# A change to a kernel

A Trainium2 kernel in raw Bass. Each change is traced through the code before it is run; then its result is given, and at the end why.

## The inputs

From the reference program:

~~~python
D_MODEL = 1024
BATCH = 1
SEQ = 1024
DEPTH = 1
DEC_BATCH = 8
DEC_SEQ = 8
PAST_LEN = 8192
PAGE_SIZE = 128
EPS = 1e-6
MIX_WIDTH = D_MODEL
POOL_WIDTH = MIX_WIDTH // 2
POOL_WINDOWS = (2, 4, 8, 16)
POOL_GROUPS = len(POOL_WINDOWS)
POOL_GROUP = POOL_WIDTH // POOL_GROUPS
POOL_MAX_WIN = max(POOL_WINDOWS)
GLA_HEADS = 4
GLA_V_WIDTH = MIX_WIDTH - POOL_WIDTH
GLA_QK_WIDTH = GLA_V_WIDTH // 2
GLA_DK = GLA_QK_WIDTH // GLA_HEADS
GLA_DV = GLA_V_WIDTH // GLA_HEADS
GLA_LOWRANK = 16
GLA_GATE_NORM = 16.0
GLA_CHUNK = 32
IN_WIDTH = POOL_WIDTH + 2 * GLA_QK_WIDTH + 2 * GLA_V_WIDTH + GLA_LOWRANK
N_EXPERT_GROUPS = 4
EXPERTS_PER_GROUP = 4
N_EXPERTS = N_EXPERT_GROUPS * EXPERTS_PER_GROUP
EXPERT_TOP_K = 2
D_EXPERT = D_MODEL // 2
kernel_name = "hymba_pool_gla_hiermoe_step"
_drawn_inputs = setup_inputs
def setup_inputs(seed: int = 0) -> dict:
    key = jax.random.key(seed)
    ks = jax.random.split(key, 24)
    f32 = jnp.float32
    def nrm(k, shape, scale):
        return jax.random.normal(k, shape, f32) * scale
    return {
        "x_prompt": nrm(ks[0], (BATCH, SEQ, D_MODEL), 1.0),
        "x_sample": nrm(ks[1], (DEC_BATCH, DEC_SEQ, D_MODEL), 1.0),
        "state_pool": nrm(ks[2], (DEPTH, DEC_BATCH, POOL_MAX_WIN - 1, POOL_WIDTH), 1.0),
        "state_gla": nrm(ks[3], (DEPTH, DEC_BATCH, GLA_HEADS, GLA_DK, GLA_DV), 0.5),
        "norm1_g": 1.0 + nrm(ks[4], (DEPTH, D_MODEL), 0.05),
        "w_in": nrm(ks[5], (DEPTH, D_MODEL, IN_WIDTH), D_MODEL ** -0.5),
        "w_gk2": nrm(ks[6], (DEPTH, GLA_LOWRANK, GLA_QK_WIDTH), GLA_LOWRANK ** -0.5),
        "b_gk": nrm(ks[7], (DEPTH, GLA_QK_WIDTH), 0.1),
        "w_pool": nrm(ks[8], (DEPTH, POOL_GROUPS, POOL_GROUP, POOL_GROUP), POOL_GROUP ** -0.5),
        "pool_scale": 1.0 + nrm(ks[9], (DEPTH, POOL_WIDTH), 0.1),
        "gla_norm_g": 1.0 + nrm(ks[10], (DEPTH, GLA_DV), 0.05),
        "w_out": nrm(ks[11], (DEPTH, MIX_WIDTH, D_MODEL), MIX_WIDTH ** -0.5),
        "norm2_g": 1.0 + nrm(ks[12], (DEPTH, D_MODEL), 0.05),
        "w_router_group": nrm(ks[13], (DEPTH, D_MODEL, N_EXPERT_GROUPS), D_MODEL ** -0.5),
        "b_router_group": nrm(ks[14], (DEPTH, N_EXPERT_GROUPS), 0.01),
        "w_router_expert": nrm(ks[15], (DEPTH, D_MODEL, N_EXPERTS), D_MODEL ** -0.5),
        "b_router_expert": nrm(ks[16], (DEPTH, N_EXPERTS), 0.01),
        "w_gate": nrm(ks[17], (DEPTH, N_EXPERTS, D_MODEL, D_EXPERT), D_MODEL ** -0.5),
        "w_up": nrm(ks[18], (DEPTH, N_EXPERTS, D_MODEL, D_EXPERT), D_MODEL ** -0.5),
        "w_down": nrm(ks[19], (DEPTH, N_EXPERTS, D_EXPERT, D_MODEL), D_EXPERT ** -0.5),
        "final_g": 1.0 + nrm(ks[20], (D_MODEL,), 0.05),
    }
def setup_inputs(seed=0):
    import zlib
    import numpy as np
    out = dict(_drawn_inputs(seed))
    spreads = {}
    factors = {'b_router_group': 3.231, 'b_router_expert': 7.606}
    for name, (base, spread) in spreads.items():
        noise = np.random.default_rng([zlib.crc32(name.encode()), seed]).standard_normal(out[name].shape)
        drawn = base * np.exp(spread * noise) if base else spread * noise
        out[name] = __import__('jax').numpy.asarray(drawn.astype(out[name].dtype))
    for name, factor in factors.items():
        out[name] = (out[name] * factor).astype(out[name].dtype)
    return out
~~~

## The kernel

This version passes the check below. Parts that the changes do not touch are left out, as marked.

~~~python
from contextlib import ExitStack
import concourse.bass as bass
from concourse import mybir
from concourse.alu_op_type import AluOpType as ALU
F32 = mybir.dt.float32
F32R = mybir.dt.float32r
BF16 = mybir.dt.bfloat16
I32 = mybir.dt.int32
ACT = mybir.ActivationFunctionType
AX = mybir.AxisListType
P = 128
D = 1024
KC = D // P
SEQ = 1024
DEC_B, DEC_T = 8, 8
NS = DEC_B * DEC_T
N = SEQ + NS
# ... lines 18 to 28 left out
HEADS = 4
DK, DV = 64, 128
LR = 16
NG, NE = 4, 16
DE = 512
EPS = 1e-6
GATE = 16.0
CLAMP = 80.0 * GATE
SB = 32
W = 160
W2 = W - P
assert 4 * W2 == P
PARTS = 6
CW = D // 4
FAR = float(4 * N)
ROUNDS = -(-N // W)
def program(nc, A, O):
    C_U, C_Q, C_K, C_V, C_G, C_L = 0, 512, 768, 1024, 1536, 2048
    w_in = A["w_in"].rearrange("l (k p) n -> p (l k) n", p=P)
    w_out = A["w_out"].rearrange("l (k p) n -> p (l k) n", p=P)
    x_rows = [A["x_prompt"][0, i * P:(i + 1) * P, :] for i in range(TT - 1)]
    x_rows.append(A["x_sample"].rearrange("a t d -> (a t) d"))
    h2_dram = nc.dram_tensor("h2_rows", [N, D], F32).ap()
    sums_dram = nc.dram_tensor("sums", [N, D], F32).ap()
    with ExitStack() as whole:
        def sb(name, shape, dt=F32, ctx=whole):
            return ctx.enter_context(nc.sbuf_tensor(name, shape, dt))
        def sem(name):
            return whole.enter_context(nc.semaphore(name))
        bank = [whole.enter_context(nc.psum_tensor(f"bank{i}", [P, 512], F32)) for i in range(8)]
        ident = sb("ident", [P, P])
        onesf = sb("onesf", [P, P])
        eps_c = sb("eps_c", [P, 1])
        rank_m = sb("rank_m", [P, NE * TT])
        table = sb("table", [P, NE, TT, PARTS], BF16)
        iota_w = sb("iota_w", [P, 2 * P])
        steps = sb("steps", [1, 1], I32)
        once = sb("once", [P, 1])
        x1 = sb("x1", [P, TT, D])
# ... lines 68 to 70 left out
        gT = sb("gT", [P, HEADS, N])
        S0 = sb("S0", [P, DEC_B, 2, DV])
        Sp = sb("Sp", [P, 2, DV])
        ring = sb("ring", [P, 4, KC, 256])
        s_w = [sem(f"s_w{j}") for j in range(4)]
        b1_all(nc, A, O, S0, Sp, s_w, halves, sb, sem, bank, ident, onesf, eps_c, uT, gT, ring, x1, w_in, w_out, x_rows,
               (C_U, C_Q, C_K, C_V, C_G, C_L))
        wdn = sb("wdn", [P, 2, 2048])
# ... lines 79 to 85 stand in the diff
    POOL_AT = U_W - U_P
    scratch = x1[:, :, :].rearrange("p a b -> p (a b)")
    hT = sb("hT", [P, KC, N], ctx=c1)
    qT = sb("qT", [P, 2, N], ctx=c1)
    kT = sb("kT", [P, 2, N], ctx=c1)
    bT = scratch[:, 5120:5120 + 2 * N].rearrange("p (a t) -> p a t", a=2)
    v = sb("v", [P, TT, 512], ctx=c1)
    lr_or_decay = sb("lr_or_decay", [P, N], ctx=c1)
    lrT = lr_or_decay
    X_AT = (0, 1, 2, 5, 6)
    xn = x1[:, 3:5, :]
    ssq = sb("ssq", [P, TT], ctx=c1)
    rstd = sb("rstd", [P, 2 * TT], ctx=c1)
    warm = sb("warm", [P, 1], ctx=c1)
    g1b = sb("g1b", [P, D], ctx=c1)
# ... lines 101 to 106 left out
    tmpa = sb("tmpa", [P, N], ctx=c1)
# ... lines 108 to 110 left out
    Pm = scratch[:, 8320:8832].rearrange("p (h t) -> p h t", h=HEADS)
# ... lines 112 to 114 left out
    qz = xn[:, 0, :].rearrange("p (w h t) -> p w h t", w=2, h=HEADS)
    KM = xn[0:NS, :, :].rearrange("p a (b d) -> p (a b) d", d=256)
    rs = scratch[:, 7808:8320]
    rmid = sb("rmid", [P, 2, SEQ // SB], ctx=c1)
    mask_p = sb("mask_p", [P, P], ctx=c1)
    mask_s = sb("mask_s", [NS, NS], ctx=c1)
    bmask = sb("bmask", [NS, DEC_B], ctx=c1)
    resets = sb("resets", [P, NS], ctx=c1)
# ... lines 123 to 183 left out
    def v_tokens(n, half):
        at = 8192 + (2048, 0, 1024)[n % 3] + 512 * half
# ... lines 186 to 203 left out
    def _(pool):
        nc.gpsimd.memset(wlr, 0.0).then_inc(s_pad, 1)
        nc.gpsimd.memset(wgk2[:], 0.0).then_inc(s_pad, 1)
        nc.gpsimd.memset(ident[:], 0.0).then_inc(s_gc, 1)
# ... lines 208 to 213 left out
        nc.gpsimd.memset(eps_c[:], EPS).then_inc(s_gc, 1)
# ... lines 215 to 238 left out
    def _(sp):
        def load_x(i):
            if i >= 5:
                sp.wait_ge(s_xn, i - 4)
            sp.dma_start(x1[0:ROWS[i], X_AT[i % 5], :], x_rows[i]).then_inc(s_x[i % 5], 16)
        def load_unit(n, src):
            sp.dma_start(ring[:, n % 4, :, :], src).then_inc(s_w[n % 4], 16)
        units = [C_K, C_Q, C_V, C_V + 256, C_U, C_U + 256, C_G, C_G + 256]
        load_x(0)
        sp.dma_start(g1b[:], A["norm1_g"].broadcast_to([P, D])).then_inc(s_g1, 16)
# ... lines 249 to 255 left out
        with nc.allow_non_contiguous_dma(reason="small vectors, one value a partition"):
            sp.dma_start(bgk[:], A["b_gk"].rearrange("l (a p) -> p (l a)", p=P)).then_inc(s_const, 16)
            sp.dma_start(pscale[:], A["pool_scale"].rearrange("l (a p) -> p (l a)", p=P)).then_inc(s_const, 16)
            sp.dma_start(gnorm[:], A["gla_norm_g"].rearrange("l p -> p l")).then_inc(s_const, 16)
        for j in range(4):
            sp.dma_start(wgk2[SB * j:SB * j + LR, :], A["w_gk2"][0]).then_inc(s_const, 16)
        sp.dma_start(wpool[:], A["w_pool"][0].rearrange("g c d -> c g d")).then_inc(s_const, 16)
        sp.dma_start(hist, A["state_pool"][0].rearrange("b t c -> (b t) c")).then_inc(s_const, 16)
        for u in range(1, 4):
            load_unit(u, w_in[:, :, units[u]:units[u] + 256])
        for b in range(DEC_B):
            sp.dma_start(O[4][0, b, 0:HIST - DEC_T, :], A["state_pool"][0, b, DEC_T:HIST, :]).then_inc(s_npo, 16)
        last = [index[("k", 1, 2)], index[("q", 1, 2)], index[("v", 0, 8)], index[("v", 0, 8)],
                index[("u", 1, 2)], index[("u", 3, 2)], index[("g", 1, 2)], index[("g", 3, 2)]]
        for n in range(4, 12):
            sp.wait_ge(s_grp, last[n - 4] + 1)
            if n < 8:
                load_unit(n, w_in[:, :, units[n]:units[n] + 256])
            if n == 6:
                for a in range(2):
                    sp.dma_start(S0[64 * a:64 * a + 64, :, :, :],
                                 A["state_gla"][0].rearrange("b (p a) k v -> a k b p v", a=2)[a]).then_inc(s_s0, 16)
# ... lines 278 to 280 left out
        sp.dma_start(O[2][0, 0], npP).then_inc(s_npo, 16)
        for b in range(DEC_B):
            sp.dma_start(O[4][0, b, HIST - DEC_T:HIST, :], npS[b * DEC_T:(b + 1) * DEC_T, :]).then_inc(s_npo, 16)
        sp.wait_ge(s_npo, 16 * (2 * DEC_B + 1))
    @blk.tensor
    def _(pe):
# ... lines 287 to 296 left out
        def group(kind, m, b):
# ... lines 298 to 318 left out
            elif kind == "q":
                tn = BLK[b][1]
                for k in range(KC):
                    pe.wait_ge(s_ql, KC * (b + 1) + k + 1)
                    whi, wlo = [q_weights(k, half)[:, m * P:(m + 1) * P] for half in range(2)]
# ... lines 324 to 329 left out
            elif kind == "v":
                r = ROWS[b]
                out = acc(n)[0:r, :]
                for k in range(KC):
# ... lines 334 to 336 left out
                    hi, lo = [v_tokens(2 * b + k // 4, half)[:, k % 4, 0:r] for half in range(2)]
# ... lines 338 to 342 left out
            else:
                t0, tn = BLK[b]
                c0 = (m % 2) * P
                for k in range(KC):
                    mm = nc.tensor.matmul(acc(n)[:, 0:tn], ring[:, u % 4, k, c0:c0 + P], hT[:, k, t0:t0 + tn],
# ... lines 348 to 367 left out
        for m in range(PG):
            t = nc.tensor.transpose(bank[0][:, m * P:m * P + DEC_B * HIST], hist[:, m * P:(m + 1) * P],
                                    ident[0:DEC_B * HIST, 0:DEC_B * HIST])
# ... lines 371 to 380 left out
        def attend_scores(c):
            T1, T2 = T1s[c % 2], T2s[c % 2]
            n = ROWS[c]
            if c >= 1:
                pe.wait_ge(s_pm, c)
                pe.wait_ge(s_khn, c)
# ... lines 387 to 402 stand in the diff
        def attend_out(c):
            n = ROWS[c]
            if c == TT - 1:
                pe.wait_ge(s_s0, 32)
            pe.wait_ge(s_pm, c + 1)
            pe.wait_ge(s_khn, c + 1)
# ... lines 409 to 411 left out
            for h in range(HEADS):
# ... lines 413 to 415 left out
                if c < TT - 1:
                    if c > 0:
                        o = nc.tensor.matmul(bank[2][:, h * P:h * P + n], Sp[:, p, :], qz[:, 1, h, 0:n],
                                             start=False, stop=True)
            if c == TT - 1:
                for b in range(DEC_B):
                    t0 = b * DEC_T
                    for p in range(2):
                        o = nc.tensor.matmul(
                            bank[2][:, 2 * p * P:2 * (p + 1) * P].rearrange("v (a t) -> v a t", a=2)[:, :, t0:t0 + DEC_T],
                            S0[:, b, p, :], qz[:, 1, 2 * p:2 * p + 2, t0:t0 + DEC_T], start=False, stop=True,
# ... lines 427 to 472 left out
    def _(act):
        def square(i):
            r = ROWS[i]
            act.wait_ge(s_x[i % 5], 16 * (i // 5 + 1))
            nc.scalar.activation(tmpa[0:r, 0:D], x1[0:r, X_AT[i % 5], :], ACT.Square, scale=D ** -0.5,
                                 accum_out=ssq[0:r, i:i + 1]).then_inc(s_ssq, 1)
            act.wait_ge(s_ssq, i + 1)
            nc.scalar.activation(rstd[0:r, TT + i:TT + i + 1], ssq[0:r, i:i + 1], ACT.Sqrt,
                                 bias=eps_c[0:r, :]).then_inc(s_rt, 1)
# ... lines 482 to 485 left out
        def evac(kind, m, b):
# ... lines 487 to 490 left out
            if kind == "lr":
                nc.scalar.copy(lrT[:, t0:t0 + tn], a[:, 0:tn]).then_inc(s_eva, 1)
            elif kind == "k":
                nc.scalar.copy(kT[:, m, t0:t0 + tn], a[:, 0:tn]).then_inc(s_eva, 1)
            elif kind == "q":
                nc.scalar.mul(qT[:, m, t0:t0 + tn], a[:, 0:tn], DK ** -0.5).then_inc(s_eva, 1)
            elif kind == "u":
                pn = min(tn, SEQ - t0)
                if pn == tn:
                    nc.scalar.copy(uT[:, m, U_P + t0:U_P + t0 + tn], a[:, 0:tn]).then_inc(s_eva, 1)
# ... lines 501 to 505 left out
            elif kind == "mix":
                nc.scalar.activation(uT[:, m, t0:t0 + tn], a[:, 0:tn], ACT.Copy,
                                     scale=pscale[:, m:m + 1]).then_inc(s_eva, 1)
# ... lines 509 to 521 left out
        for k in range(KC):
            nc.scalar.copy(q_weights(k, 0), ring[:, 1, k, :]).then_inc(s_qh, 1)
        def split_hi(k, src, hi, lo):
            nc.scalar.copy(hi, src).then_inc(s_qh, 1)
# ... lines 526 to 531 left out
        def v_tile_hi(n):
# ... lines 533 to 537 left out
            nc.scalar.copy(v_tokens(n, 0)[:, :, 0:r], hT[:, k0:k0 + 4, t0:t0 + r]).then_inc(s_th, 1)
        for m in range(2):
# ... lines 540 to 544 left out
            nc.scalar.activation(tmpa[:], tmpa[:], ACT.Exp, scale=-1.0).then_inc(s_a, 1)
            act.wait_ge(s_a, 2 * m + 2)
            nc.scalar.activation(tmpa[:], tmpa[:], ACT.Ln, bias=1.0).then_inc(s_za, 1)
# ... lines 548 to 558 left out
        for k in range(KC):
# ... lines 560 to 563 left out
            nc.scalar.copy(v_weights(k, 0).rearrange("p (u n) -> p u n", u=2), ring[:, 2:4, k, :]).then_inc(s_vh, 1)
# ... lines 565 to 577 left out
        def exps(c):
            n = ROWS[c]
            T1, T2 = T1s[c % 2], T2s[c % 2]
            act.wait_ge(s_args, c + 1)
            if c < TT - 1:
                nc.scalar.activation(T1.rearrange("p a b t -> p (a b t)"),
                                     T1.rearrange("p a b t -> p (a b t)"), ACT.Exp, scale=1.0 / GATE)
                nc.scalar.activation(T2.rearrange("p a b t -> p (a b t)"),
                                     T2.rearrange("p a b t -> p (a b t)"), ACT.Exp,
                                     scale=1.0 / GATE).then_inc(s_exp, 1)
            else:
                nc.scalar.activation(T1[:, :, :, 0:n].rearrange("p a b t -> p (a b) t"),
                                     T1[:, :, :, 0:n].rearrange("p a b t -> p (a b) t"), ACT.Exp, scale=1.0 / GATE)
                nc.scalar.activation(T2[:, :, 0, 0:n], T2[:, :, 0, 0:n], ACT.Exp, scale=1.0 / GATE).then_inc(s_exp, 1)
        def keys_rows(c):
            n = ROWS[c]
            act.wait_ge(s_score, c + 1)
            nc.scalar.copy(khN[0:n, :, :], bank[1][0:n, 0:256].rearrange("p (a d) -> p a d", a=2)).then_inc(s_khn, 1)
        def squares(c):
            act.wait_ge(s_o, c + 1)
            nc.scalar.activation(o2 if ROWS[c] == P else o2.rearrange("p (h t) -> p h t", h=HEADS)[:, :, 0:NS],
                                 bank[2][:, :] if ROWS[c] == P else
                                 bank[2][:, :].rearrange("p (h t) -> p h t", h=HEADS)[:, :, 0:NS],
                                 ACT.Square).then_inc(s_sq, 1)
        def inv_root(c):
# ... lines 603 to 605 left out
            nc.scalar.activation(rs, bank[4][:, :], ACT.Ln, bias=eps_c[:]).then_inc(s_a, 1)
            act.wait_ge(s_a, 5 + c)
            nc.scalar.activation(rs, rs, ACT.Exp, scale=-0.5).then_inc(s_rs, 1)
# ... lines 609 to 616 left out
        for c in range(TT):
            if c == 4:
                act.wait_ge(s_np, 1)
                nc.scalar.copy(npP, bank[0][0:HIST, :])
                nc.scalar.copy(npS, bank[1][0:NS, :]).then_inc(s_npev, 1)
# ... lines 622 to 636 left out
    def _(dve):
# ... lines 638 to 677 left out
        for k in range(KC):
            dve.wait_ge(s_qh, k + 1)
            nc.vector.tensor_tensor(q_weights(k, 1), ring[:, 1, k, :], q_weights(k, 0).bitcast(F32),
                                    ALU.subtract).then_inc(s_ql, 1)
        splits = [KC]
        def split_lo(k, src, hi, lo):
            splits[0] += 1
            dve.wait_ge(s_qh, splits[0])
            nc.vector.tensor_tensor(lo, src, hi.bitcast(F32), ALU.subtract).then_inc(s_ql, 1)
# ... lines 687 to 692 left out
        for m in range(2):
            dve.wait_ge(s_za, m + 1)
            nc.vector.scalar_tensor_tensor(out=bT[:, m, :], in0=bT[:, m, :], scalar=0.0, in1=tmpa[:], op0=ALU.min,
                                           op1=ALU.subtract).then_inc(s_b, 1)
# ... lines 697 to 709 left out
        def args(c):
            n = ROWS[c]
            B = bT[:, :, c * P:c * P + n]
            T1, T2 = T1s[c % 2], T2s[c % 2]
# ... lines 714 to 728 left out
            else:
# ... lines 730 to 736 left out
                nc.vector.tensor_scalar(T2[:, :, 0, 0:n], B, -1.0, CLAMP, ALU.mult, ALU.min).then_inc(s_args, 1)
        def decayed_k(c):
            n = ROWS[c]
            T1, T2 = T1s[c % 2], T2s[c % 2]
# ... lines 741 to 756 left out
        def decayed_q(c):
# ... lines 758 to 762 left out
            for a in range(2):
                rows = slice(64 * a, 64 * a + 64)
# ... lines 765 to 768 left out
        def mask_scores(c):
            n = ROWS[c]
            dve.wait_ge(s_score, c + 1)
            S = bank[0][:, :].rearrange("p (h t) -> p h t", h=HEADS)
# ... lines 773 to 803 left out
        def pool_group(m):
# ... lines 805 to 824 left out
            nc.vector.tensor_copy(full[:, SEQ:SEQ + NS], edge[:, 32:32 + NS]).then_inc(s_pool, 1)
# ... lines 826 to 832 left out
        def v_tile_lo(n):
            r, t0, k0 = ROWS[n // 2], n // 2 * P, n % 2 * 4
            dve.wait_ge(s_th, n + 1)
            nc.vector.tensor_tensor(v_tokens(n, 1)[:, :, 0:r], hT[:, k0:k0 + 4, t0:t0 + r],
                                    v_tokens(n, 0)[:, :, 0:r].bitcast(F32), ALU.subtract).then_inc(s_tl, 1)
        for k in range(KC):
            dve.wait_ge(s_vh, k + 1)
            nc.vector.tensor_tensor(v_weights(k, 1).rearrange("p (u n) -> p u n", u=2), ring[:, 2:4, k, :],
                                    v_weights(k, 0).bitcast(F32).rearrange("p (u n) -> p u n", u=2),
                                    ALU.subtract).then_inc(s_vl, 1)
# ... lines 843 to 874 left out
        def state_add(b):
            dve.wait_ge(s_ku, b + 1)
            for a in range(2):
                src = bank[[0, 3][b % 2]][64 * a:64 * a + 64, :].rearrange("p (q x) -> p q x", q=2)[
# ... lines 879 to 891 left out
        nc.vector.tensor_tensor(KM, khN[0:NS, :, :].rearrange("p a d -> p (a d)").unsqueeze(1).broadcast_to(
            [NS, DEC_B, 256]), bmask[:].unsqueeze(2).broadcast_to([NS, DEC_B, 256]), ALU.mult).then_inc(s_km, 1)
# ... lines 894 to 908 left out
def b2_all(nc, A, O, S0, Sp, s_w, sb, sem, e_w, wdn, bank, ident, onesf, eps_c, uT, gT, ring, x1, x_rows, h2_dram,
           sums_dram, rank_m, table, iota_w, steps, once):
    c2 = ExitStack()
    whi = sb("whi", [P, KC, 512], F32R, ctx=c2)
    wlo = sb("wlo", [P, KC, 512], F32R, ctx=c2)
# ... lines 914 to 919 left out
    ssq = sb("ssq2", [P, TT], ctx=c2)
    root = sb("root2", [P, TT], ctx=c2)
    rstd = sb("rstd2", [P, TT], ctx=c2)
    L = sb("L", [P, TT, NG + NE], ctx=c2)
    before = sb("before", [P, P], BF16, ctx=c2)
# ... lines 925 to 931 left out
    both = sb("both", [P, TT, 4], ctx=c2)
# ... lines 933 to 968 left out
    def _(pool):
# ... lines 970 to 998 left out
        nc.gpsimd.tensor_copy(table[:, :, :, 5].rearrange("p (g j) t -> p t g j", g=NG),
                              later[:].unsqueeze(2).broadcast_to([P, TT, NG, 4])).then_inc(r_fl, 1)
    @blk.sync
    def _(sp):
        sp.dma_start(g2b[:], A["norm2_g"].broadcast_to([P, D])).then_inc(r_c, 16)
        sp.wait_ge(r_wz, 1)
        with nc.allow_non_contiguous_dma(reason="router weights, 16 and 64 bytes a row"):
            sp.dma_start(wr[:, :, 0:NG], A["w_router_group"][0].rearrange("(k p) n -> p k n", p=P)).then_inc(r_c, 16)
            sp.dma_start(wr[:, :, NG:NG + NE], A["w_router_expert"][0].rearrange("(k p) n -> p k n", p=P)).then_inc(r_c, 16)
        sp.dma_start(rb[:, 0:NG], A["b_router_group"].broadcast_to([P, NG])).then_inc(r_c, 16)
        sp.dma_start(rb[:, NG:], A["b_router_expert"].broadcast_to([P, NE])).then_inc(r_c, 16)
        for i in range(TT):
            sp.dma_start(x1[0:ROWS[i], i, :], x_rows[i]).then_inc(r_xt[i], 16)
# ... lines 1012 to 1016 left out
        for u in (4, 5):
            dst, src = expert_unit(A, ring, wdn, u, 0)
            sp.dma_start(dst, src).then_inc(e_w[u], 16)
        sp.wait_ge(r_wl, 2 * KC)
        for u in range(4):
            dst, src = expert_unit(A, ring, wdn, u, 0)
            sp.dma_start(dst, src).then_inc(e_w[u], 16)
        for i in range(TT):
            sp.wait_ge(r_h2, i + 1)
            sp.dma_start(h2_dram[i * P:i * P + ROWS[i], :], h2[0:ROWS[i], i % 2, :]).then_inc(r_hout[i % 2], 16)
            sp.dma_start(sums_dram[i * P:i * P + ROWS[i], :], x1[0:ROWS[i], i, :]).then_inc(r_xout, 16)
# ... lines 1028 to 1096 left out
    def _(act):
# ... lines 1098 to 1105 left out
        def tile_hi(n):
# ... lines 1107 to 1110 left out
            nc.scalar.copy(ahi[:, n % 2, 4:8, 0:r], gT[:, :, t0:t0 + r]).then_inc(r_ah, 1)
        def weights_hi(h):
            for j in (2 * h, 2 * h + 1):
                act.wait_ge(s_w[j], 48)
            for k in range(KC):
# ... lines 1116 to 1119 left out
                nc.scalar.copy(whi[:, k, :].rearrange("p (u n) -> p u n", u=2),
                               ring[:, 2 * h:2 * h + 2, k, :]).then_inc(r_wh, 1)
# ... lines 1122 to 1126 left out
        for i in range(TT):
# ... lines 1128 to 1134 left out
            nc.scalar.activation(h2[0:r, i % 2, :], x1[0:r, i, :], ACT.Square, scale=D ** -0.5,
                                 accum_out=ssq[0:r, i:i + 1]).then_inc(r_ssq, 1)
            act.wait_ge(r_ssq, i + 1)
            nc.scalar.activation(root[0:r, i:i + 1], ssq[0:r, i:i + 1], ACT.Sqrt,
                                 bias=eps_c[0:r, :]).then_inc(r_root, 1)
# ... lines 1140 to 1147 left out
    def _(dve):
# ... lines 1149 to 1166 left out
        def tile_lo(n):
# ... lines 1168 to 1171 left out
            nc.vector.tensor_tensor(alo[:, n % 2, 4:8, 0:r], gT[:, :, t0:t0 + r],
                                    ahi[:, n % 2, 4:8, 0:r].bitcast(F32), ALU.subtract).then_inc(r_al, 1)
        def weights_lo(h):
            for k in range(KC):
                dve.wait_ge(r_wh, KC * h + k + 1)
                nc.vector.tensor_tensor(wlo[:, k, :].rearrange("p (u n) -> p u n", u=2),
                                        ring[:, 2 * h:2 * h + 2, k, :],
                                        whi[:, k, :].bitcast(F32).rearrange("p (u n) -> p u n", u=2),
                                        ALU.subtract).then_inc(r_wl, 1)
# ... lines 1181 to 1226 left out
        nc.vector.tensor_tensor(t4[:], gl, b(s1[:], [P, TT, NG]), ALU.subtract).then_inc(r_exd, 1)
# ... lines 1228 to 1233 left out
        nc.vector.tensor_tensor(s2[:], s2[:], s1[:], ALU.subtract).then_inc(r_exd, 1)
        for oh, m in ((oh1, M1), (oh2, M2)):
            link(nc.vector.tensor_tensor(m[:].rearrange("p t (g j) -> p t g j", g=NG),
                                         ohg[:].unsqueeze(3).broadcast_to([P, TT, NG, 4]),
                                         oh[:].unsqueeze(2).broadcast_to([P, TT, NG, 4]), ALU.mult))
        link(nc.vector.memset(M1[NS:P, TT - 1, :], 0.0))
        link(nc.vector.memset(M2[NS:P, TT - 1, :], 0.0))
# ... lines 1241 to 1257 left out
        for part in (2, 3, 4):
            link(nc.vector.tensor_copy(table[:, :, :, part], rest))
            if part < 4:
                link(nc.vector.tensor_tensor(rest, rest, table[:, :, :, part], ALU.subtract))
# ... lines 1262 to 1264 left out
        link(nc.vector.tensor_scalar(rank_m[:].rearrange("p (e t) -> p t e", e=NE), rank, -1.0, None, ALU.add))
        link(nc.vector.tensor_reduce(mxc[:, 0:1], bank[6][:, 0:NE], axis=AX.X, op=ALU.max))
        link(nc.vector.tensor_scalar(rlim[:, 0:ROUNDS], rlim[:, 0:ROUNDS], mxc[:, 0:1], float(NE), ALU.is_lt, ALU.mult))
        link(nc.vector.tensor_reduce(mxc[:, 1:2], rlim[:, 0:ROUNDS], axis=AX.X, op=ALU.add))
        link(nc.vector.tensor_copy(steps[0:1, 0:1], mxc[0:1, 1:2]))
        link(nc.vector.tensor_scalar(once[:], mxc[:, 1:2], float(NE), FAR, ALU.is_le, ALU.mult))
    block.close()
    c2.close()
def expert_unit(A, ring, wdn, u, e):
    if u < 4:
# ... lines 1275 to 1282 stand in the diff
    chunk = sb("chunk", [P, 1], ctx=c3)
    xT = sb("xT", [P, KC, W], ctx=c3)
    oh = sb("oh", [P, TT, 2 * P], BF16, ctx=c3)
    facts = sb("facts", [P, TT, PARTS], BF16, ctx=c3)
    far = sb("far", [P, 2], ctx=c3)
    tok = sb("tok", [P, 2], ctx=c3)
    base = sb("base", [P, 2], ctx=c3)
    skip = sb("skip", [P, 2], ctx=c3)
    below = sb("below", [P, 2], ctx=c3)
    to = sb("to", [P, 4, 2], ctx=c3)
    lists = sb("lists", [P, 4, 2], I32, ctx=c3)
    lists_now = sb("lists_now", [P, 4, 2], I32, ctx=c3)
    lists_out = sb("lists_out", [P, 4, 2], I32, ctx=c3)
    weight = sb("weight", [P, 2], ctx=c3)
    weight_now = sb("weight_now", [P, 2], ctx=c3)
# ... lines 1298 to 1318 stand in the diff
    e_far, e_now, e_last = sem("e_far"), sem("e_now"), sem("e_last")
    e_hold = sem("e_hold")
    e_rk = sem("e_rk")
    e_chunk = sem("e_chunk")
    e_g, e_same = sem("e_g"), sem("e_same")
# ... lines 1324 to 1331 stand in the diff
    blk = block.enter_context(nc.Block())
    def count(eng):
        return eng.value_load(steps[0:1, 0:1], min_val=NE, max_val=NE * ROUNDS)
# ... lines 1335 to 1341 stand in the diff
                         ).then_inc(e_g, 16)
# ... lines 1343 to 1349 stand in the diff
    def _(pool):
        def parts(t):
            return t.rearrange("t (c d) -> (t c) d", d=CW)
        y_prompt, y_sample = O[0][0], O[1].rearrange("a t d -> (a t) d")
        def fetch(dst, src, lst, which, signal):
            nc.gpsimd.indirect_dma_start(out=dst, out_offset=None, in_=src,
                                         in_offset=bass.IndirectOffsetOnAxis(ap=lst[:, 0, which:which + 1], axis=0)
                                         ).then_inc(signal, 16)
        def rows_x():
# ... lines 1359 to 1375 stand in the diff
        pool.sem_inc(e_free, 1)
        pool.sem_inc(e_hold, 2)
        for k in range(4):
            nc.gpsimd.memset(chunk[k * W2:(k + 1) * W2, :], float(k)).then_inc(e_chunk, 1)
        pool.wait_ge(e_idx, 1)
        rows_x()
        nc.gpsimd.memset(hold_at[:], 0.0).then_inc(e_sent, 1)
# ... lines 1383 to 1385 left out
        pool.wait_ge(e_xt, 3)
        hold()
        rows_x()
        rows_old()
        with pool.Fori(0, n - 1) as i:
            pool.wait_ge(e_hold, i * 3 + 3)
            pool.wait_ge(e_last, i + 1)
# ... lines 1393 to 1399 stand in the diff
            pool.wait_ge(e_xt, i * 3 + 6)
            hold()
            rows_x()
            pool.wait_ge(e_out, i * 96 + 96)
            pool.sem_inc(e_free, 1)
            pool.wait_ge(e_hold, i * 3 + 5)
            pool.wait_ge(e_now, i * 2 + 4)
# ... lines 1407 to 1417 left out
    def _(pe):
# ... lines 1419 to 1424 left out
        def rows_in(left):
            for h in range(2):
                for k in range(4):
                    x = nc.tensor.transpose(bank[4 + h][:, k * P:(k + 1) * P],
                                            xg[:, (4 * h + k) * P:(4 * h + k + 1) * P], ident[:])
                x.then_inc(e_xt, 1)
            pe.wait_ge(e_xl, left)
            for h in range(2):
                x = nc.tensor.transpose(bank[6][:, h * P:(h + 1) * P], xg2[:, h * P:(h + 1) * P], ident[:])
            x.then_inc(e_xt, 1)
        def gate_up(f, side):
            c0 = (f % 2) * P
            u = 2 * (f // 2) + side
            for k in range(KC):
                x = nc.tensor.matmul(bank[f % 2][:, side * 256:side * 256 + W],
                                     ring[:, u, k, c0:c0 + P], xT[:, k, :],
# ... lines 1441 to 1476 stand in the diff
        def step(i, first):
            pe.wait_ge(e_xe, i * 3 + 3)
            for f in range(4):
                pe.wait_ge(e_h, i * 4 + (1 if f < 2 else f))
# ... lines 1481 to 1486 stand in the diff
                    left_sums()
                gate_up(f, 1)
                if first and f == 0:
# ... lines 1490 to 1515 stand in the diff
        pe.wait_ge(e_xg, 16)
        rows_in(16)
        pe.wait_ge(e_same, 3)
        step(0, True)
        with pe.Fori(1, n) as i:
            step(i, False)
        pe.wait_ge(e_sq, n * 3 + 1)
        left_sums()
# ... lines 1524 to 1546 stand in the diff
            nc.scalar.activation(root[:, 0:1], ssq[:, 1:2], ACT.Sqrt, bias=ssq[:, 3:4]).then_inc(e_rt, 1)
            act.wait_ge(e_ms, i + 2)
            nc.scalar.activation(root[:, 1:2], bank[6][:, 2 * P:2 * P + 1], ACT.Sqrt, bias=eps_c[:]).then_inc(e_rt, 1)
    @blk.vector
    def _(dve):
        def onehot(e):
            nc.vector.tensor_copy(facts[:], table[:, bass.ds(e, 1), :, :].rearrange("p o t f -> p (o t) f"))
            nc.vector.tensor_tensor(oh[:], iota_w[:].unsqueeze(1).broadcast_to([P, TT, 2 * P]),
                                    rank_m[:, bass.ds(e * TT, TT)].unsqueeze(2).broadcast_to([P, TT, 2 * P]),
                                    ALU.is_equal).then_inc(e_oh, 1)
        def lower(e):
            nc.vector.tensor_scalar(rank_m[:, bass.ds(e * TT, TT)], rank_m[:, bass.ds(e * TT, TT)], float(-W), None,
                                    ALU.add).then_inc(e_rk, 1)
        def indices(s):
# ... lines 1561 to 1563 left out
            nc.vector.tensor_scalar(skip[:], sums[:, :, 5], once[:], None, ALU.mult)
# ... lines 1565 to 1572 left out
            nc.vector.scalar_tensor_tensor(out=to[:, 2, :], in0=base[:], scalar=once[:], in1=skip[:], op0=ALU.add,
                                           op1=ALU.subtract).then_inc(e_far, 1)
            nc.vector.tensor_tensor(to[:, 1, :], base[:], skip[:], ALU.add)
            dve.wait_ge(e_far, s * 6 + 4)
            nc.vector.tensor_scalar(below[:], to[:, 2, :], float(SEQ), 4 * FAR, ALU.is_lt, ALU.mult).then_inc(e_far, 1)
            dve.wait_ge(e_far, s * 6 + 5)
            nc.vector.scalar_tensor_tensor(out=to[:, 3, :], in0=to[:, 2, :], scalar=float(-SEQ), in1=below[:],
                                           op0=ALU.add, op1=ALU.add).then_inc(e_far, 1)
            dve.wait_ge(e_far, s * 6 + 6)
            nc.vector.tensor_copy(lists[:, :, 0], to[:, :, 0])
            nc.vector.scalar_tensor_tensor(out=lists[:, :, 1], in0=to[:, :, 1], scalar=4.0,
                                           in1=chunk[:].broadcast_to([P, 4]), op0=ALU.mult,
# ... lines 1585 to 1591 stand in the diff
        dve.wait_ge(e_oh, 1)
        lower(0)
        dve.wait_ge(e_ix, 1)
        dve.wait_ge(e_chunk, 4)
        indices(0)
        nc.vector.memset(ssq[:], 0.0).then_inc(e_same, 1)
        nc.vector.tensor_reduce(same1[:], ident[:].rearrange("p (j t) -> p t j", j=4), axis=AX.X,
                                op=ALU.add).then_inc(e_same, 1)
        dve.wait_ge(e_same, 2)
        nc.vector.tensor_copy(same[:], same1[:].unsqueeze(1).broadcast_to([P, 4, W2])).then_inc(e_same, 1)
        dve.wait_ge(e_g, 80)
        def x_out(base):
            for h in range(2):
                dve.wait_ge(e_xt, base + h + 1)
                nc.vector.tensor_copy(xT[:, 4 * h:4 * h + 4, 0:P],
                                      bank[4 + h][:, :].rearrange("p (k t) -> p k t", t=P)).then_inc(e_xe, 1)
            dve.wait_ge(e_xt, base + 3)
# ... lines 1609 to 1614 stand in the diff
        dve.wait_ge(e_oh, 2)
        lower(1)
        with dve.Fori(0, n) as i:
            for f in range(4):
# ... lines 1619 to 1624 stand in the diff
                    dve.wait_ge(e_idx, i + 1)
                    nc.vector.tensor_copy(lists_now[:], lists[:]).then_inc(e_now, 1)
                    nc.vector.tensor_copy(weight_now[:], weight[:]).then_inc(e_now, 1)
                    dve.wait_ge(e_now, i * 2 + 2)
                    dve.wait_ge(e_ix, i + 2)
                    indices(i + 1)
                    dve.wait_ge(e_rk, i + 2)
# ... lines 1632 to 1663 stand in the diff
_INS = ["x_prompt", "x_sample", "state_pool", "state_gla", "norm1_g", "w_in", "w_gk2", "b_gk", "w_pool", "pool_scale",
        "gla_norm_g", "w_out", "norm2_g", "w_router_group", "b_router_group", "w_router_expert", "b_router_expert",
        "w_gate", "w_up", "w_down", "final_g"]
_OUTS = [(1, SEQ, D), (DEC_B, DEC_T, D), (1, 1, HIST, PW), (1, 1, HEADS, DK, DV), (1, DEC_B, HIST, PW),
         (1, DEC_B, HEADS, DK, DV)]
def kernel(**inputs):
    import numpy as _np
# ... lines 1671 to 1679 left out
    outs = [nc.dram_tensor(f"out_{i}", s, F32, kind="ExternalOutput").ap() for i, s in enumerate(_OUTS)]
# ... lines 1681 to 1683 left out
~~~

## The check

Each version is built for the chip and then run in the instruction-level simulator with its race detector on. The run must end, and the outputs must be finite and agree with the reference within bounds. A version can fail by a data race, a semaphore race, a deadlock, NaN or inf, wrong values, a read of memory that it has not written, or a refusal by the build. The simulator fills memory that was never written with NaN and refuses most reads of bytes that still belong to an earlier tile. The race detector takes semaphore waits and drains, with what follows from them, as order. Queue order serves between TensorE's matmuls and transposes, except in the row-tile case below; on another engine it does not order a compute instruction's write after an earlier compute instruction's read, whatever the distance. It also counts as data races, when nothing orders them, two engines on one PSUM bank and 32-partition quadrant, reads included; two matmuls from different row tiles of one tiling mode into one bank and quadrant; and two Pool instructions in which different Q7 cores both read or both write the same 16 partitions, the cores being counted from each operand's start partition. A wait on an engine's compute instruction covers its earlier compute instructions. Most reads of SBUF or PSUM bytes last written under another tensor's name are refused, padding included.

## Change 1, to the kernel above

~~~diff
--- before.py
+++ after.py
@@ -79,7 +79,7 @@
         e_w = [sem(f"e_w{u}") for u in range(6)]
         b2_all(nc, A, O, S0, Sp, s_w, sb, sem, e_w, wdn, bank, ident, onesf, eps_c, uT, gT, ring, x1, x_rows, h2_dram,
                sums_dram, rank_m, table, iota_w, steps, once)
-        b3_all(nc, A, O, sb, sem, e_w, ring, wdn, bank, ident, eps_c, h2_dram, sums_dram, rank_m, table, iota_w, steps, once)
+        b3_all(nc, A, O, sb, sem, e_w, ring, wdn, bank, ident, eps_c, x1, h2_dram, sums_dram, rank_m, table, iota_w, steps, once)
 def b1_all(nc, A, O, S0, Sp, s_w, halves, sb, sem, bank, ident, onesf, eps_c, uT, gT, ring, x1, w_in, w_out, x_rows, cols):
     C_U, C_Q, C_K, C_V, C_G, C_L = cols
     c1 = ExitStack()
@@ -387,16 +387,16 @@
             else:
                 pe.wait_ge(s_histev, 1)
             pe.wait_ge(s_kq, c + 1)
-            S = bank[0][:, :].rearrange("s (h t) -> s h t", h=HEADS)
-            for p in range(2):
-                hs = slice(2 * p, 2 * p + 2)
+            for h in range(HEADS):
+                p = h // 2
                 if c < TT - 1:
                     for i in range(4):
                         m = SB * (i + 1)
-                        ts = slice(SB * i, SB * (i + 1))
-                        nc.tensor.matmul(S[0:m, hs, ts], T2[:, p, i, 0:m], qz[:, 0, hs, ts], start=True, stop=True)
+                        nc.tensor.matmul(bank[0][0:m, h * P + SB * i:h * P + SB * (i + 1)], T2[:, p, i, 0:m],
+                                         qz[:, 0, h, SB * i:SB * (i + 1)], start=True, stop=True)
                 else:
-                    nc.tensor.matmul(S[0:n, hs, 0:n], T2[:, p, 0, 0:n], qz[:, 0, hs, 0:n], start=True, stop=True)
+                    nc.tensor.matmul(bank[0][0:n, h * P:h * P + n], T2[:, p, 0, 0:n], qz[:, 0, h, 0:n],
+                                     start=True, stop=True)
             for p in range(2):
                 t = nc.tensor.transpose(bank[1][0:n, p * P:(p + 1) * P], T1[:, 2, p, 0:n], ident[:])
             t.then_inc(s_score, 1)
@@ -1275,8 +1275,8 @@
         w = (A["w_gate"], A["w_up"])[u % 2].rearrange("l e (k p) n -> (l e) p k n", p=P)
         return ring[:, u, :, :], w[e, :, :, (u // 2) * 256:(u // 2 + 1) * 256]
     w = A["w_down"].rearrange("l e (k p) n -> (l e) p k n", p=P)
-    return wdn[:, u - 4, :].rearrange("p (k n) -> p k n", k=4), w[e, :, :, (u - 4) * 512:(u - 3) * 512]
-def b3_all(nc, A, O, sb, sem, e_w, ring, wdn, bank, ident, eps_c, h2_dram, sums_dram, rank_m, table, iota_w, steps, once):
+    return wdn[:, u - 4, :].rearrange("p (k n) -> p k n", k=2), w[e, :, 2 * (u - 4):2 * (u - 3), :]
+def b3_all(nc, A, O, sb, sem, e_w, ring, wdn, bank, ident, eps_c, rows, h2_dram, sums_dram, rank_m, table, iota_w, steps, once):
     c3 = ExitStack()
     xg = sb("xg", [P, D], ctx=c3)
     xg2 = sb("xg2", [P, CW], ctx=c3)
@@ -1298,21 +1298,19 @@
     sg = sb("sg", [P, 2, W], ctx=c3)
     hold_at = sb("hold_at", [P, 1], ctx=c3)
     hid = sb("hid", [P, 4, W], ctx=c3)
-    yT = sb("yT", [P, KC, P], ctx=c3)
-    yT2 = sb("yT2", [P, 2, 4, W2], ctx=c3)
-    old = sb("old", [P, D], ctx=c3)
+    hs = sb("hs", [P, 4, 2, P], F32R, ctx=c3)
+    wdhi = sb("wdhi", [P, 4, D], F32R, ctx=c3)
+    wdlo = sb("wdlo", [P, 4, D], F32R, ctx=c3)
+    old, z, ot, squares, gfb = [rows[:, j, :] for j in range(5)]
     old2 = sb("old2", [P, CW], ctx=c3)
-    z = sb("z", [P, D], ctx=c3)
     z2 = sb("z2", [P, CW], ctx=c3)
-    ot = sb("ot", [P, D], ctx=c3)
     ot2 = sb("ot2", [P, CW], ctx=c3)
-    squares = sb("squares", [P, D + CW], ctx=c3)
+    squares2 = sb("squares2", [P, CW], ctx=c3)
     ssq = sb("ssq3", [P, 4], ctx=c3)
     root = sb("root3", [P, 2], ctx=c3)
     rstd = sb("rstd3", [P, 2], ctx=c3)
     same1 = sb("same1", [P, W2], ctx=c3)
     same = sb("same", [P, 4, W2], ctx=c3)
-    gfb = sb("gfb", [P, D], ctx=c3)
     gf2 = sb("gf2", [P, CW], ctx=c3)
     e_oh, e_ix, e_idx = sem("e_oh"), sem("e_ix"), sem("e_idx")
     e_free = sem("e_free")
@@ -1324,8 +1322,9 @@
     e_xg, e_xl, e_xt, e_xe = sem("e_xg"), sem("e_xl"), sem("e_xt"), sem("e_xe")
     e_sent = sem("e_sent")
     e_gu, e_si, e_h = sem("e_gu"), sem("e_si"), sem("e_h")
-    e_yt, e_ya, e_yd = sem("e_yt"), sem("e_ya"), sem("e_yd")
-    e_yr, e_old, e_z, e_sq, e_s0 = sem("e_yr"), sem("e_old"), sem("e_z"), sem("e_sq"), sem("e_s0")
+    e_hh, e_hl, e_wh, e_wl = sem("e_hh"), sem("e_hl"), sem("e_wh"), sem("e_wl")
+    e_y, e_yl = sem("e_y"), sem("e_yl")
+    e_old, e_z, e_sq, e_s0 = sem("e_old"), sem("e_z"), sem("e_sq"), sem("e_s0")
     e_ms, e_rt, e_rs, e_ot = sem("e_ms"), sem("e_rt"), sem("e_rs"), sem("e_ot")
     e_out, e_fin = sem("e_out"), sem("e_fin")
     block = ExitStack()
@@ -1335,7 +1334,7 @@
     @blk.sync
     def _(sp):
         n = count(sp)
-        sp.dma_start(gfb[:], A["final_g"].rearrange("(o d) -> o d", o=1).broadcast_to([P, D])).then_inc(e_g, 16)
+        sp.dma_start(gfb, A["final_g"].rearrange("(o d) -> o d", o=1).broadcast_to([P, D])).then_inc(e_g, 16)
         for j in range(4):
             sp.dma_start(gf2[j * W2:(j + 1) * W2, :],
                          A["final_g"][j * CW:(j + 1) * CW].rearrange("(o d) -> o d", o=1).broadcast_to([W2, CW])
@@ -1343,7 +1342,10 @@
         with sp.Fori(0, n - 1) as i:
             e = (i + 1) % NE
             for u in range(6):
-                sp.wait_ge(e_gu if u < 4 else e_yt, i * 4 + (2 if u in (0, 1, 4) else 4))
+                if u < 4:
+                    sp.wait_ge(e_gu, i * 4 + (2 if u < 2 else 4))
+                elif u == 4:
+                    sp.wait_ge(e_yl, i + 1)
                 dst, src = expert_unit(A, ring, wdn, u, bass.ds(e, 1))
                 sp.dma_start(dst, src.rearrange("o p k n -> p (o k) n")).then_inc(e_w[u], 16)
     @blk.gpsimd
@@ -1359,17 +1361,17 @@
             fetch(xg[:], h2_dram, lists, 0, e_xg)
             fetch(xg2[:], parts(h2_dram), lists, 1, e_xl)
         def rows_old():
-            fetch(old[:], sums_dram, lists_now, 0, e_old)
+            fetch(old, sums_dram, lists_now, 0, e_old)
             fetch(old2[:], parts(sums_dram), lists_now, 1, e_old)
         def send(kind, dst, rows, main, left, signal):
             for which, (to_, src, last) in enumerate(((dst, main, rows - 1), (parts(dst), left, 4 * rows - 1))):
                 nc.gpsimd.indirect_dma_start(
-                    out=to_, in_=src[:], in_offset=None, bounds_check=last,
+                    out=to_, in_=src, in_offset=None, bounds_check=last,
                     out_offset=bass.IndirectOffsetOnAxis(ap=lists_out[:, kind, which:which + 1], axis=0),
                     oob_is_err=False).then_inc(signal, 16)
         def send_results(signal):
-            send(2, y_prompt, SEQ, ot, ot2, signal)
-            send(3, y_sample, NS, ot, ot2, signal)
+            send(2, y_prompt, SEQ, ot, ot2[:], signal)
+            send(3, y_sample, NS, ot, ot2[:], signal)
         def hold():
             nc.gpsimd.tensor_tensor(hold_at[:], ident[:, 0:1], ident[:, 1:2], ALU.add).then_inc(e_hold, 1)
         n = count(pool)
@@ -1393,7 +1395,7 @@
             pool.wait_ge(e_z, i * 3 + 4)
             pool.wait_ge(e_ot, i * 2 + 2)
             hold()
-            send(1, sums_dram, N, z, z2, e_out)
+            send(1, sums_dram, N, z, z2[:], e_out)
             send_results(e_out)
             pool.wait_ge(e_hold, i * 3 + 4)
             pool.wait_ge(e_idx, i + 3)
@@ -1441,36 +1443,22 @@
                                      start=k == 0, stop=k == KC - 1)
             if side:
                 x.then_inc(e_gu, 1)
-        def down(j, q, ks):
-            d = 2 * j + q
-            for k in ks:
-                x = nc.tensor.matmul(bank[2 + j % 2][:, q * 256:q * 256 + W],
-                                     wdn[:, d // 4, k * 512 + (d % 4) * P:k * 512 + (d % 4 + 1) * P],
-                                     hid[:, k, :], start=k == 0, stop=k == 3)
-            if q == 1 and k == 3:
-                x.then_inc(e_yt, 1)
-        def first_downs(i):
-            pe.wait_ge(e_ya, i * 2 + 1)
-            pe.wait_ge(e_yd, i * 2 + 1)
-            pe.wait_ge(e_w[4], i * 16 + 16)
-            down(0, 0, (0, 1))
-            down(1, 0, (0, 1))
-            pe.wait_ge(e_h, i * 4 + 4)
-            down(0, 0, (2,))
-            down(1, 0, (2,))
-            pe.wait_ge(e_h, i * 4 + 5)
-            down(0, 0, (3,))
-            down(0, 1, range(4))
-            down(1, 0, (3,))
-            down(1, 1, range(4))
-        def main_back(h):
+        def down(k):
+            hi, lo = hs[:, k, 0, :], hs[:, k, 1, :]
+            for h in range(2):
+                whi, wlo = [w[:, k, h * 512:(h + 1) * 512] for w in (wdhi, wdlo)]
+                nc.tensor.matmul(bank[2 + h][:, :], hi, whi, start=k == 0, stop=False)
+                nc.tensor.matmul(bank[2 + h][:, :], hi, wlo, start=False, stop=False)
+                x = nc.tensor.matmul(bank[2 + h][:, :], lo, whi, start=False, stop=k == 3)
+                if k == 3:
+                    x.then_inc(e_y, 1)
+        def left_down():
             for k in range(4):
-                x = nc.tensor.transpose(bank[4 + h][:, k * P:(k + 1) * P], yT[:, 4 * h + k, :], ident[:])
-            x.then_inc(e_yr, 1)
-        def left_back():
-            for h in range(2):
-                x = nc.tensor.transpose(bank[6][:, h * P:(h + 1) * P], yT2[:, h, :, :], ident[:])
-            x.then_inc(e_yr, 1)
+                for j in range(4):
+                    at = (k % 2) * D + j * CW
+                    x = nc.tensor.matmul(bank[1][W2 * j:W2 * (j + 1), 0:CW], hid[:, k, P:W],
+                                         wdn[:, k // 2, at:at + CW], start=k == 0, stop=k == 3)
+            x.then_inc(e_yl, 1)
         def left_sums():
             nc.tensor.matmul(bank[6][:, 2 * P:2 * P + 1], same[:, :, :], ssq[:, 2:3],
                              start=True, stop=True).then_inc(e_ms, 1)
@@ -1481,6 +1469,8 @@
                 if f % 2 == 0:
                     pe.wait_ge(e_w[f], i * 16 + 16)
                     pe.wait_ge(e_w[f + 1], i * 16 + 16)
+                if f == 1:
+                    pe.wait_ge(e_z, i * 3 + 1)
                 gate_up(f, 0)
                 if f == 0:
                     pe.wait_ge(e_sq, i * 3 + 1)
@@ -1490,26 +1480,18 @@
                     pe.wait_ge(e_oh, 2)
                     pe.wait_ge(e_idx, 1)
                     indices()
-            first_downs(i)
+            for k in range(4):
+                pe.wait_ge(e_wl, i * 4 + k + 1)
+                pe.wait_ge(e_hl, i * 4 + k + 1)
+                if k == 0:
+                    pe.wait_ge(e_z, i * 3 + 1)
+                down(k)
             pe.wait_ge(e_xg, i * 16 + 32)
-            pe.wait_ge(e_z, i * 3 + 1)
             rows_in(i * 16 + 32)
-            pe.wait_ge(e_ya, i * 2 + 2)
-            pe.wait_ge(e_w[5], i * 16 + 16)
-            for q in range(2):
-                down(2, q, range(4))
-            pe.wait_ge(e_xe, i * 3 + 6)
-            pe.wait_ge(e_yd, i * 2 + 2)
-            main_back(0)
-            for q in range(2):
-                down(3, q, range(4))
+            left_down()
             pe.wait_ge(e_oh, i + 3)
             pe.wait_ge(e_idx, i + 2)
             indices()
-            pe.wait_ge(e_ya, i * 2 + 3)
-            pe.wait_ge(e_yd, i * 2 + 3)
-            main_back(1)
-            left_back()
         n = count(pe)
         pe.wait_ge(e_oh, 1)
         indices()
@@ -1524,23 +1506,23 @@
     @blk.scalar
     def _(act):
         n = count(act)
-        act.sem_inc(e_ya, 1)
         act.sem_inc(e_sq, 1)
         with act.Fori(0, n) as i:
             for f in range(4):
                 act.wait_ge(e_gu, i * 4 + f + 1)
                 nc.scalar.activation(sg[:, f % 2, :], bank[f % 2][:, 0:W], ACT.Silu).then_inc(e_si, 1)
-            for j in (0, 2):
-                act.wait_ge(e_yt, i * 4 + j + 1)
-                y = bank[2][:, :].rearrange("p (q t) -> p q t", q=2)
-                nc.scalar.copy(yT[:, 2 * j:2 * j + 2, :], y[:, :, 0:P])
-                nc.scalar.copy(yT2[:, :, j, :], y[:, :, P:W]).then_inc(e_ya, 1)
+                for k in ((0,), (1,), (2, 3), ())[f]:
+                    if k % 2 == 0:
+                        act.wait_ge(e_w[4 + k // 2], i * 16 + 16)
+                    nc.scalar.copy(wdhi[:, k, :], wdn[:, k // 2, (k % 2) * D:(k % 2 + 1) * D]).then_inc(e_wh, 1)
+                act.wait_ge(e_h, i * 4 + f + 2)
+                nc.scalar.copy(hs[:, f, 0, :], hid[:, f, 0:P]).then_inc(e_hh, 1)
             for h in range(2):
                 act.wait_ge(e_z, i * 3 + h + 2)
                 nc.scalar.activation(squares[:, h * 512:(h + 1) * 512], z[:, h * 512:(h + 1) * 512], ACT.Square,
                                      scale=D ** -0.5, accum_out=ssq[:, h:h + 1]).then_inc(e_sq, 1)
             act.wait_ge(e_z, i * 3 + 4)
-            nc.scalar.activation(squares[:, D:], z2[:], ACT.Square, scale=D ** -0.5,
+            nc.scalar.activation(squares2[:], z2[:], ACT.Square, scale=D ** -0.5,
                                  accum_out=ssq[:, 2:3]).then_inc(e_sq, 1)
             act.wait_ge(e_s0, i + 1)
             act.wait_ge(e_sq, i * 3 + 3)
@@ -1585,7 +1567,6 @@
                                            op1=ALU.add).then_inc(e_idx, 1)
         n = count(dve)
         dve.sem_inc(e_h, 1)
-        dve.sem_inc(e_yd, 1)
         dve.sem_inc(e_z, 1)
         nc.vector.memset(bank[7][:, 0:2 * PARTS], 0.0)
         onehot(0)
@@ -1609,6 +1590,14 @@
             nc.vector.tensor_copy(xT[:, :, P:W].rearrange("p (j h) t -> p h j t", h=2),
                                   bank[6][:, 0:KC * W2].rearrange("p (h j t) -> p h j t", h=2, t=W2)
                                   ).then_inc(e_xe, 1)
+        def gated_lo(i, f):
+            dve.wait_ge(e_hh, i * 4 + f + 1)
+            nc.vector.tensor_tensor(hs[:, f, 1, :], hid[:, f, 0:P], hs[:, f, 0, :].bitcast(F32),
+                                    ALU.subtract).then_inc(e_hl, 1)
+        def weights_lo(i, k):
+            dve.wait_ge(e_wh, i * 4 + k + 1)
+            nc.vector.tensor_tensor(wdlo[:, k, :], wdn[:, k // 2, (k % 2) * D:(k % 2 + 1) * D],
+                                    wdhi[:, k, :].bitcast(F32), ALU.subtract).then_inc(e_wl, 1)
         x_out(0)
         dve.wait_ge(e_sent, 1)
         onehot(1)
@@ -1619,6 +1608,8 @@
                 dve.wait_ge(e_si, i * 4 + f + 1)
                 nc.vector.tensor_tensor(hid[:, f, :], sg[:, f % 2, :], bank[f % 2][:, 256:256 + W],
                                         ALU.mult).then_inc(e_h, 1)
+                if f == 3:
+                    gated_lo(i, 3)
                 if f == 0:
                     dve.wait_ge(e_xg, i * 16 + 16)
                     dve.wait_ge(e_xl, i * 16 + 16)
@@ -1632,32 +1623,30 @@
                     onehot((i + 2) % NE)
                     dve.wait_ge(e_oh, i + 3)
                     lower((i + 2) % NE)
-            for j in (1, 3):
-                dve.wait_ge(e_yt, i * 4 + j + 1)
-                y = bank[3][:, :].rearrange("p (q t) -> p q t", q=2)
-                nc.vector.tensor_copy(yT[:, 2 * j:2 * j + 2, :], y[:, :, 0:P])
-                nc.vector.tensor_copy(yT2[:, :, j, :], y[:, :, P:W]).then_inc(e_yd, 1)
-                if j == 1:
-                    x_out(i * 3 + 3)
+                if f < 3:
+                    gated_lo(i, f)
+                    for k in ((0,), (1,), (2, 3))[f]:
+                        weights_lo(i, k)
+            x_out(i * 3 + 3)
             dve.wait_ge(e_free, i + 1)
             nc.vector.tensor_copy(lists_out[:], lists_now[:]).then_inc(e_last, 1)
             dve.wait_ge(e_old, i * 32 + 32)
             for h in range(2):
-                dve.wait_ge(e_yr, i * 3 + h + 1)
-                nc.vector.scalar_tensor_tensor(out=z[:, h * 512:(h + 1) * 512], in0=bank[4 + h][:, :],
+                dve.wait_ge(e_y, i * 2 + h + 1)
+                nc.vector.scalar_tensor_tensor(out=z[:, h * 512:(h + 1) * 512], in0=bank[2 + h][:, :],
                                                scalar=weight_now[:, 0:1], in1=old[:, h * 512:(h + 1) * 512],
                                                op0=ALU.mult, op1=ALU.add).then_inc(e_z, 1)
-            dve.wait_ge(e_yr, i * 3 + 3)
-            nc.vector.scalar_tensor_tensor(out=z2[:], in0=bank[6][:, 0:CW], scalar=weight_now[:, 1:2], in1=old2[:],
+            dve.wait_ge(e_yl, i + 1)
+            nc.vector.scalar_tensor_tensor(out=z2[:], in0=bank[1][:, 0:CW], scalar=weight_now[:, 1:2], in1=old2[:],
                                            op0=ALU.mult, op1=ALU.add).then_inc(e_z, 1)
             dve.wait_ge(e_sq, i * 3 + 2)
             nc.vector.tensor_tensor(ssq[:, 3:4], ssq[:, 0:1], eps_c[:], ALU.add).then_inc(e_s0, 1)
             dve.wait_ge(e_z, i * 3 + 4)
-            for c, (out, src, g) in enumerate(((ot, z, gfb), (ot2, z2, gf2))):
+            for c, (out, src, g) in enumerate(((ot, z, gfb), (ot2[:], z2[:], gf2[:]))):
                 dve.wait_ge(e_rt, i * 2 + c + 1)
                 nc.vector.reciprocal(rstd[:, c:c + 1], root[:, c:c + 1]).then_inc(e_rs, 1)
                 dve.wait_ge(e_rs, i * 2 + c + 1)
-                nc.vector.scalar_tensor_tensor(out=out[:], in0=src[:], scalar=rstd[:, c:c + 1], in1=g[:],
+                nc.vector.scalar_tensor_tensor(out=out, in0=src, scalar=rstd[:, c:c + 1], in1=g,
                                                op0=ALU.mult, op1=ALU.mult).then_inc(e_ot, 1)
     block.close()
     c3.close()
~~~

### Trace

1. Hunks, in the diff's order.
- Call and signature of `b3_all`: `x1` enters as `rows`.
- `attend_scores`: one matmul per head into `bank[0]` instead of one per pair of heads.
- `expert_unit`: a `wdn` unit holds two k slices of 1024 columns.
- Buffers: `yT`, `yT2` go; `hs`, `wdhi`, `wdlo` (F32R) and `squares2` come; `old, z, ot, squares, gfb` become rows 0 to 4 of `x1`.
- Semaphores: `e_yt, e_ya, e_yd, e_yr` go; `e_hh, e_hl, e_wh, e_wl, e_y, e_yl` come.
- SP: the `wdn` reload waits on `e_yl`.
- Pool: `[:]` moves to the callers.
- PE: `down` writes banks 2 and 3, `left_down` writes `bank[1]` by quadrant; new `e_z` waits.
- ACT: copies into `wdhi` and `hs[:, f, 0, :]`.
- DVE: `gated_lo`, `weights_lo`; `z` from banks 2 and 3, `z2` from `bank[1]`.

2. Scores. For h=1, i=2 the output is `bank[0][0:96, 192:224]`, stationary `T2[:, 0, 2, 0:96]`, moving `qz[:, 0, 1, 64:96]`. The old view `S[0:96, 1, 64:96]` names those bytes. Every matmul has `start=True, stop=True` on its own columns, and a start clears bits, not data. The scores are unchanged.

3. Layout of `wdn`. Unit 4 takes `w[e, :, 0:2, :]`, unit 5 takes `2:4`, each 2 × 1024 = 2048 elements. Readers use `wdn[:, k // 2, (k % 2) * D ...]`; k=3 gives unit 5, columns 1024 to 2048. Writer and readers agree.

4. Values. `down` uses `hs[:, k]` (features × 128 tokens) as stationary and 512 weight columns as moving, so bank 2+h holds tokens × columns 512h onward, which is the layout of `z`. The sum is hi·hi + hi·lo + lo·hi, all operands F32R in SBUF, one start per bank at k=0. `left_down` puts token t, chunk j on partition 32j+t; `chunk` is set to k on partitions `k * W2` onward and the index is 4·token + chunk, so `old2` matches.

5. Can four open groups share `bank[1]`? The Trainium skill, "PSUM — Partial Sum Buffer", states that a starting matmul clears bits only on the quadrants it writes and that groups in different quadrants are independent; its warning concerns groups in one quadrant. Here M=32 and j picks the quadrant. All four contract over 128 partitions, so they are column tiles of one row tile. Is an output at partition 96 legal? The Trainium skill, "TensorE: Matmul & The Clock Gate", lists 0, 32, 64 and 96 as tile positions taken from the output's start partition. It also notes a bug for bus quadrant 3 in a weight-bus table, which leaves a small doubt about j=3.

6. `bank[1]` in time. `e_h` starts at 1; product f of trip i brings it to 4i+f+2. `e_z` starts at 1 and reaches 3i+2, 3i+3, 3i+4.
- Does `left_down` overwrite gate/up f=3 too early? PE waits `e_hl` 4i+4 (4, 24 at i=5, 4n at the last trip). That is `gated_lo(i, 3)`, issued on DVE after the product that reads the bank, itself behind `e_si`. Both readers are covered.
- `z2` reads after `e_yl` i+1.
- The next `gate_up(1, 0)` waits `e_z` 3(i+1)+1 = 3i+4, the increment of `z2`. At i=0 the wait for 1 is met by `dve.sem_inc(e_z, 1)`.

7. Banks 2 and 3. `e_y` rises at k=3, once per h, on the last matmul into that bank: 2i+1, 2i+2, the values DVE waits for. The next `down(0)` waits `e_z` 3i+4. No read overlaps a write.

8. `hs`, `wdhi`, `wdlo`, `hid`.
- Writers before the first read: ACT writes `wdhi[k]` behind `e_w[4]` (k=0, 1) or `e_w[5]` (k=2, 3) at 16i+16, four `e_wh` per trip; DVE waits 4i+k+1; PE waits `e_wl` and `e_hl` 4i+k+1. ACT reads `hid[f]` behind `e_h` 4i+f+2; DVE rereads it behind `e_hh`.
- Overwrites in trip i+1: ACT waits `e_gu` 4(i+1)+f+1, a PE instruction after all downs of trip i. PE had waited `e_wl` and `e_hl` 4i+4, so DVE's reads of `wdhi`, `hs` and `hid` precede it as well. DVE's writes follow `e_si`, which follows that `e_gu`.
- `left_down` reads `wdn` and `hid[:, k, P:W]` behind the chain `e_w`, `e_wh`, `e_wl` and behind `e_hl`.

9. Reload of `wdn`. SP waits `e_yl` i+1 before unit 4, and unit 5 is issued after that wait. `e_yl` comes from the last PE reader, which follows `e_wl` 4i+4 and so ACT's and DVE's reads. One DMA is in flight per `e_w[u]`, so 16i+16 has one meaning.

10. Waits removed with the old block. `e_z` before `rows_in` guarded banks 4 to 6 against the `z` reads, which have moved. Those banks keep `x_out` as reader, covered by `pe.wait_ge(e_xe, i * 3 + 3)`. ACT's Sqrt reads `bank[6]` behind `e_ms`; the next `rows_in` follows `e_hl`, which follows `e_hh` from a later ACT instruction. The final `left_sums` waits `e_sq` 3n+1, behind `e_z`, behind the last `x_out`. The `e_w[4]`, `e_w[5]` waits moved to ACT. Nothing lost its guard.

11. Is there a cycle? Trip i+1: PE runs `gate_up(0, 0)` and `left_sums`, which frees ACT's last Sqrt, then DVE's `ot2`. ACT's `wdhi[0]` needs SP, which needs `e_gu` 4i+4 and `e_yl` i+1, both from trip i. DVE at f=0 needs `e_ix` i+3, raised at the end of PE's step i. PE's `e_xg` 16i+48 needs Pool past `e_ot` 2i+2, `e_idx` i+3 and `e_xt` 3i+6, none of which depends on that `rows_in`. The last trip gets its `e_xg` from Pool's trip n−2. Every wait points backwards.

12. Rows of `x1`. All five views keep the name `x1`. `old` and `gfb` come by DMA, `z` and `ot` by DVE, each before its first read; `squares` is only written. `z` and `ot` are rewritten behind `e_free` i+1, `old` behind Pool's `e_z` wait. Does the `gfb` load race the stores of `x1` to `sums_dram` on `r_xout`? The wait on `r_xout` would stand in lines that are left out.

13. Space. Added: 4 + 16 + 16 + 1 = 37 KiB. Removed: 4 + 1 + 4 + 4 + 4 + 5 + 4 = 26 KiB. Growth is 11 KiB; the printed buffers of `b3_all` come to about 60 KiB. The total cannot be formed, since lines 68 to 70 are left out.

14. Weighing. No printed line gives a race, a cycle or a wrong index. The riskiest new access is `left_down` into `bank[1]`, closed before by `pe.wait_ge(e_hl, i * 4 + k + 1)` at k=3 and after by `pe.wait_ge(e_z, i * 3 + 1)` at f=1. The open doubts are a refusal at partition 96 or for space, then the reuse of `x1`. The version is expected to pass.

Verdict before the run: it passes the check (chance of passing: 70 in 100).

### Result

The version passed the check. It also gave the right result on a Trainium2 chip.

## Why change 1 passed

A near version failed with a data race:

~~~text
PsumBankConflict: PSUM bank conflict (core 0): DVE READ(bank6) and the earlier PE WRITE(bank6) both use PSUM bank 6, partitions 0-31, and nothing orders them: the earlier instruction is PE instruction #1739 and engine DVE is only synchronized with PE instructions through #1730.
Prior Instruction I-4224 :  PE Matmult out=[dt.float32@bank6_set+256:[[512, 32], [1, 256]]] in=[dt.float32@wdn_set+2048:[[4096, 128], [1, 256]], dt.float32@hid_set+448:[[640, 128], [1, 32]]] start_tensor_calc=False stop_tensor_calc=False tile_size=(128, 32) tile_position=(0, 0) 
[cut]
~~~

From that version to this one (the hunks that bear on the fault; one other is left out):

~~~diff
--- before.py
+++ after.py
@@ -1457,9 +1457,9 @@
                 for j in range(4):
                     at = (k % 2) * D + j * CW
-                    x = nc.tensor.matmul(bank[6][W2 * j:W2 * (j + 1), CW:2 * CW], hid[:, k, P:W],
+                    x = nc.tensor.matmul(bank[1][W2 * j:W2 * (j + 1), 0:CW], hid[:, k, P:W],
                                          wdn[:, k // 2, at:at + CW], start=k == 0, stop=k == 3)
             x.then_inc(e_yl, 1)
         def left_sums():
-            nc.tensor.matmul(bank[1][:, W:W + 1], same[:, :, :], ssq[:, 2:3],
+            nc.tensor.matmul(bank[6][:, 2 * P:2 * P + 1], same[:, :, :], ssq[:, 2:3],
                              start=True, stop=True).then_inc(e_ms, 1)
         def step(i, first):
@@ -1470,4 +1470,6 @@
                     pe.wait_ge(e_w[f], i * 16 + 16)
                     pe.wait_ge(e_w[f + 1], i * 16 + 16)
+                if f == 1:
+                    pe.wait_ge(e_z, i * 3 + 1)
                 gate_up(f, 0)
                 if f == 0:
@@ -1636,5 +1638,5 @@
                                                op0=ALU.mult, op1=ALU.add).then_inc(e_z, 1)
             dve.wait_ge(e_yl, i + 1)
-            nc.vector.scalar_tensor_tensor(out=z2[:], in0=bank[6][:, CW:2 * CW], scalar=weight_now[:, 1:2], in1=old2[:],
+            nc.vector.scalar_tensor_tensor(out=z2[:], in0=bank[1][:, 0:CW], scalar=weight_now[:, 1:2], in1=old2[:],
                                            op0=ALU.mult, op1=ALU.add).then_inc(e_z, 1)
             dve.wait_ge(e_sq, i * 3 + 2)
~~~

The tight spot is the PSUM bank for `left_down`. On PE it follows `rows_in(i * 16 + 32)` with no wait between them. The last `e_xt` increment of `rows_in` releases DVE's `x_out`, which reads `bank[6][:, 0:KC * W2]`, columns 0 to 255, behind `dve.wait_ge(e_xt, base + 3)` alone.

The near version sent `left_down` to `bank[6][W2 * j:W2 * (j + 1), CW:2 * CW]`. The message names that write: I-4224, `bank6_set+256`, 32 partitions, `wdn_set+2048` and `hid_set+448`, which is k=2, j=0 (2 × 160 + 128). The DVE read is the copy in `x_out`: k=2, j=0 is the ninth matmul of `left_down`, so PE #1730, nine before #1739, is the last transpose of `rows_in`, and the other printed DVE read of `bank[6]` in that loop, for `z2`, waits on `e_yl`.

The deciding rule comes from the message and the Trainium skill, "PSUM — Partial Sum Buffer": two engines on one bank and quadrant collide even on disjoint columns.

This version writes `bank[1][W2 * j:W2 * (j + 1), 0:CW]`, a bank `x_out` never reads. Its earlier readers, the Silu and the product at f=3, precede `pe.wait_ge(e_hl, i * 4 + k + 1)` at k=3. The read for `z2` waits on `e_yl`. The next `gate_up` into that bank waits on `pe.wait_ge(e_z, i * 3 + 1)` at f=1, met by the previous trip's `z2`. Within `step`, the remaining writes to `bank[6]`, `left_sums` and the transposes of `rows_in`, follow `pe.wait_ge(e_xe, i * 3 + 3)`; the final `left_sums` follows `pe.wait_ge(e_sq, n * 3 + 1)`.

The trace in hindsight. Step 6 decided it: it closed `bank[1]` on both sides of `left_down`. Step 10 closed `bank[6]` through `e_xe`, but no step noted that `x_out` reads `bank[6]` while `left_down` runs. Step 13's "about 60 KiB" holds, since with `TT` = 9 the printed buffers of `b3_all` add up to 61,644 bytes a partition. Steps 12 and 13 rested on left-out lines, and step 11's `e_xg` for the last trip partly so. The build settles space, the simulator pass settles the ordering of the `x1` reuse for the detector, and the chip run settles the output at partition 96 for these inputs.

To carry over. When a change gives a matmul a new PSUM destination, list every other engine's access to that bank and quadrant that the neighbouring PE increments release, and find the wait on each side; free columns in a bank that another engine is reading do not make it safe.
